# A change to a kernel

A Trainium2 kernel in Tile. Each change is traced through the code before it is run; then its result is given, and at the end why.

## The inputs

From the reference program:

~~~python
D_MODEL = 1024
BATCH = 1
SEQ = 1024
DEPTH = 1
CHUNK = 64
W_LRU = D_MODEL
LRU_HEADS = 16
LRU_HEAD_DIM = W_LRU // LRU_HEADS
CONV_WIDTH = 4
LRU_C = 8.0
W_POOL = D_MODEL
POOL_WINDOWS = (2, 4, 8, 16)
POOL_GROUPS = len(POOL_WINDOWS)
POOL_GROUP_DIM = W_POOL // POOL_GROUPS
LN_EPS = 1e-5
DEEPNORM_ALPHA = (2.0 * DEPTH) ** 0.25
DEEPNORM_BETA = (8.0 * DEPTH) ** -0.25
IN_WIDTH = 2 * W_LRU + 2 * W_POOL + 2 * D_MODEL
kernel_name = "hybrid_rglru_multiscale_pool_gated"
_drawn_inputs = setup_inputs
def setup_inputs(seed: int = 0) -> dict:
    key = jax.random.key(seed)
    ks = jax.random.split(key, 20)
    f32 = jnp.float32
    x = jax.random.normal(ks[0], (BATCH, SEQ, D_MODEL), f32)
    w_in = jax.random.normal(ks[1], (DEPTH, D_MODEL, IN_WIDTH), f32) * D_MODEL ** -0.5
    b_in = 0.01 * jax.random.normal(ks[2], (DEPTH, IN_WIDTH), f32)
    conv_w = jax.random.normal(ks[3], (DEPTH, CONV_WIDTH, W_LRU), f32) * CONV_WIDTH ** -0.5
    conv_b = 0.01 * jax.random.normal(ks[4], (DEPTH, W_LRU), f32)
    w_rgate = jax.random.normal(ks[5], (DEPTH, LRU_HEADS, LRU_HEAD_DIM, LRU_HEAD_DIM), f32) * LRU_HEAD_DIM ** -0.5
    b_rgate = 0.01 * jax.random.normal(ks[6], (DEPTH, W_LRU), f32)
    w_igate = jax.random.normal(ks[7], (DEPTH, LRU_HEADS, LRU_HEAD_DIM, LRU_HEAD_DIM), f32) * LRU_HEAD_DIM ** -0.5
    b_igate = 0.01 * jax.random.normal(ks[8], (DEPTH, W_LRU), f32)
    a_c = jax.random.uniform(ks[9], (DEPTH, W_LRU), f32, 0.9, 0.999)
    sig = a_c ** (1.0 / LRU_C)
    lru_lambda = jnp.log(sig) - jnp.log1p(-sig)
    w_pool = jax.random.normal(ks[10], (DEPTH, POOL_GROUPS, POOL_GROUP_DIM, POOL_GROUP_DIM), f32) * POOL_GROUP_DIM ** -0.5
    b_pool = 0.01 * jax.random.normal(ks[11], (DEPTH, W_POOL), f32)
    pool_scale = 1.0 + 0.1 * jax.random.normal(ks[12], (DEPTH, W_POOL), f32)
    w_proj_a = jax.random.normal(ks[13], (DEPTH, W_LRU, D_MODEL), f32) * (W_LRU ** -0.5 * DEEPNORM_BETA)
    w_proj_b = jax.random.normal(ks[14], (DEPTH, W_POOL, D_MODEL), f32) * (W_POOL ** -0.5 * DEEPNORM_BETA)
    w_out = jax.random.normal(ks[15], (DEPTH, D_MODEL, D_MODEL), f32) * (D_MODEL ** -0.5 * DEEPNORM_BETA)
    b_out = 0.01 * jax.random.normal(ks[16], (DEPTH, D_MODEL), f32)
    ln_gain = 1.0 + 0.02 * jax.random.normal(ks[17], (DEPTH, D_MODEL), f32)
    ln_bias = 0.02 * jax.random.normal(ks[18], (DEPTH, D_MODEL), f32)
    return {"x": x, "w_in": w_in, "b_in": b_in, "conv_w": conv_w, "conv_b": conv_b,
            "w_rgate": w_rgate, "b_rgate": b_rgate, "w_igate": w_igate, "b_igate": b_igate,
            "lru_lambda": lru_lambda, "w_pool": w_pool, "b_pool": b_pool, "pool_scale": pool_scale,
            "w_proj_a": w_proj_a, "w_proj_b": w_proj_b, "w_out": w_out, "b_out": b_out,
            "ln_gain": ln_gain, "ln_bias": ln_bias}
def setup_inputs(seed=0):
    import zlib
    import numpy as np
    out = dict(_drawn_inputs(seed))
    spreads = {}
    factors = {'b_in': 8.0,
     'conv_b': 8.0,
     'w_rgate': 2.686,
     'b_rgate': 200.0,
     'b_igate': 200.0,
     'b_pool': 8.0,
     'pool_scale': 6.966,
     'b_out': 6.838,
     'ln_gain': 23.812,
     'ln_bias': 24.028}
    for name, (base, spread) in spreads.items():
        noise = np.random.default_rng([zlib.crc32(name.encode()), seed]).standard_normal(out[name].shape)
        drawn = base * np.exp(spread * noise) if base else spread * noise
        out[name] = __import__('jax').numpy.asarray(drawn.astype(out[name].dtype))
    for name, factor in factors.items():
        out[name] = (out[name] * factor).astype(out[name].dtype)
    return out
~~~

## The kernel

This version passes the check below.

~~~python
from contextlib import ExitStack
import concourse.bass as bass
import concourse.tile as tile
from concourse import mybir
from concourse._compat import with_exitstack
F32 = mybir.dt.float32
F32R = mybir.dt.float32r
AF = mybir.ActivationFunctionType
ALU = mybir.AluOpType
P = 128
S = 1024
D = 1024
NK = D // P
H = 512
ALPHA = 2.0 ** 0.25
LRU_C = 8.0
EPS = 1e-5
WINDOWS = (2, 4, 8, 16)
PAD = 16
WARM = 8
NW = 14
NWORK = 10
FIRST = 100000
AHEAD = 500
C_BIN = 0
C_CONVB = 48
C_CONVW = 56
C_BR = 88
C_BI = 96
C_LAM = 104
C_BP = 112
C_PS = 120
NPC = 128
@with_exitstack
def layer_kernel(ctx: ExitStack, tc: tile.TileContext, xq, x, w_in, par, wg, w_pool, wpa, wpb, w_out, rows, out):
    nc = tc.nc
    def pool(name, bufs, space=None):
        kw = {} if space is None else {"space": space}
        return ctx.enter_context(tc.tile_pool(name=name, bufs=bufs, **kw))
    const = pool("const", 1)
    xpool = pool("xpool", 28)
    wpool = pool("wpool", NW)
    kpool = pool("kpool", NWORK)
    epool = pool("epool", 4)
    gpool = pool("gpool", 2)
    psum = pool("psum", 8, bass.MemoryType.PSUM)
    dram = pool("dram", 8, bass.MemoryType.DRAM)
    def xt(name, dt=F32R, shape=(P, 2, H)):
        return xpool.tile(list(shape), dt, tag="x", name=name)
    def wt(name, dt=F32R, shape=(P, 2, H)):
        return wpool.tile(list(shape), dt, tag="w", name=name)
    def kt(name, dt=F32, w=S):
        return kpool.tile([P, w], dt, tag="k", name=name)
    def et(name):
        return epool.tile([P, H], F32, tag="e", name=name)
    def bank(name):
        return psum.tile([P, H], F32, tag="ps", name=name)
    ctx.enter_context(tc.manual_schedule(engines={mybir.EngineType.PE, mybir.EngineType.Pool}))
    HALF = [slice(0, H), slice(H, S)]
    V, A = nc.vector, nc.scalar
    par_sb = const.tile([P, NPC], F32, name="par_sb")
    def pcol(base, c):
        return par_sb[:, base + c:base + c + 1]
    def split(raw, hi, lo):
        A.copy(hi, raw)
        V.tensor_tensor(lo, raw, hi.bitcast(F32), ALU.subtract)
    def passes(ps, w, m, first, last):
        (wh, wl), (mh, ml) = w, m
        for i, (a, b) in enumerate(((wh, mh), (wh, ml), (wl, mh))):
            nc.tensor.matmul(ps, a, b, start=first and i == 0, stop=last and i == 2, skip_group_check=True)
    KQ = 4
    class Weights:
        def __init__(self, name, w1, w2):
            self.name, self.out, self.tiles = name, {}, {}
            self.ra, self.rb = wt(f"ra_{name}", F32), wt(f"rb_{name}", F32)
            nc.sync.dma_start(self.ra, w1)
            nc.sync.dma_start(self.rb, w2)
        def pair(self, tag, js):
            hi, lo = self.tiles[tag] = wt(f"{tag}h_{self.name}"), wt(f"{tag}l_{self.name}")
            for i, j in enumerate(js):
                self.out[j] = (hi[:, i, :], lo[:, i, :])
            return hi, lo
        def split(self, tag, raw, js):
            split(raw, *self.pair(tag, js))
        def sums67(self):
            ra, rb = self.ra, self.rb
            self.p23, self.p14 = wt(f"p23_{self.name}", F32), wt(f"p14_{self.name}", F32)
            V.tensor_tensor(self.p14[:, 0, :], rb[:, 0, :], rb[:, 1, :], ALU.add)
            V.tensor_tensor(self.p23[:, 0, :], self.p14[:, 0, :], ra[:, 0, :], ALU.add)
            V.tensor_tensor(self.p23[:, 1, :], ra[:, 0, :], rb[:, 0, :], ALU.add)
        def sum53(self):
            V.tensor_tensor(self.p14[:, 1, :], self.p23[:, 0, :], self.ra[:, 1, :], ALU.add)
        def split4(self):
            hl = wt(f"wd_{self.name}")
            split(self.rb[:, 1, :], hl[:, 0, :], hl[:, 1, :])
            self.out[4] = (hl[:, 0, :], hl[:, 1, :])
        def step(self, js):
            if js == "12":
                self.split("wa", self.ra, (1, 2))
            elif js == "67":
                self.sums67()
                self.split("wb", self.p23, (6, 7))
            elif js == "53":
                self.sum53()
                self.split("wc", self.p14, (5, 3))
            else:
                self.split4()
    def product(ps, w, X, j, first, last):
        for q in range(KQ):
            sl = slice(q * P, (q + 1) * P)
            passes(ps, (w[j][0][:, sl], w[j][1][:, sl]), X[j][q], first and q == 0, last and q == KQ - 1)
    class Group:
        def __init__(self, name, w, X, *takes):
            self.name, self.w, self.X, self.takes = name, w, X, takes
        def mul(self, ps, j, first, last):
            product(ps, self.w, self.X, j, first, last)
        def copied(self, n, ps):
            t = et(f"{n}_{self.name}")
            with tc.high_priority(offset=FIRST):
                A.copy(t, ps)
            return t
        def take(self, i, *args):
            with tc.high_priority(offset=FIRST):
                self.takes[i](*args)
        def m1(self):
            self.a = bank(f"a_{self.name}")
            self.mul(self.a, 1, True, False)
            self.t1 = self.copied("m1", self.a)
        def m2(self):
            e = bank(f"e_{self.name}")
            self.mul(e, 2, True, True)
            self.take(0, e, self.t1)
        def m6(self):
            self.mul(self.a, 6, False, False)
            self.u2 = self.copied("u2", self.a)
        def m7(self):
            self.c = bank(f"c_{self.name}")
            self.mul(self.c, 7, True, False)
            self.t7 = self.copied("m7", self.c)
        def m5(self):
            self.mul(self.a, 5, False, False)
            self.take(3, self.a, self.t7)
        def m4(self):
            self.mul(self.c, 4, False, True)
            self.take(2, self.c, self.u2)
        def m3(self):
            self.mul(self.a, 3, False, True)
            self.take(1, self.a)
        def sums(self, between):
            self.m7()
            between()
            self.a = bank(f"a_{self.name}")
            self.mul(self.a, 6, True, False)
            self.u2 = self.copied("u2", self.a)
            self.m4()
            self.m5()
        def rest1(self):
            b = bank(f"b_{self.name}")
            self.mul(b, 1, True, True)
            self.t1 = self.copied("m1", b)
            with tc.high_priority(offset=FIRST):
                self.takes[4](self.t1)
        def rest3(self):
            self.mul(self.a, 3, False, True)
            self.take(1, self.a, self.t1)
    XA, ZA, XB, ZB, GA, GB = (8 * i for i in range(6))
    order = [("G", 0)]
    for c in range(6):
        order += [("A", c), ("G", c + 1)]
    order += [("A", 6), ("G", 7), ("A", 7)] + [("B", c) for c in range(NK)]
    def blocks_of(kind, c):
        if kind == "A":
            return XA + c, ZA + c
        if kind == "B":
            return XB + c, ZB + c
        sec = GA if c < 4 else GB
        return sec + c % 4, sec + c % 4 + 4
    def weights_steps(i):
        kind, c = order[i]
        n1, n2 = blocks_of(kind, c)
        return Weights(f"{kind}{c}", w_in[n1], w_in[n2])
    def load_group(i):
        with tc.high_priority(offset=AHEAD):
            w = weights_steps(i)
            for js in ("67", "53", "4", "12") if i >= len(order) - 2 else ("12", "67", "4", "53"):
                w.step(js)
        return w.out
    gw = {}
    def load_g(c):
        raw = gpool.tile([P, P], F32, tag="gr", name=f"gr{c}")
        hi = gpool.tile([P, P], F32R, tag="gh", name=f"gh{c}")
        lo = gpool.tile([P, P], F32R, tag="gl", name=f"gl{c}")
        nc.sync.dma_start(raw, wg[c])
        split(raw, hi, lo)
        gw[c] = hi, lo
    HEAD = [slice(0, 64), slice(64, 128)]
    LO, HI = HEAD
    sc_a = const.tile([P, 8], F32, name="sc_a")
    sc_t = const.tile([P, 8], F32, name="sc_t")
    nps = const.tile([P, 8], F32, name="nps")
    def both(t, m1):
        for sl in HALF:
            V.tensor_tensor(t[:, sl], t[:, sl], m1, ALU.add)
    y_d = {n: dram.tile([NK, P, S], F32, tag=f"y{n}", name=f"y{n}") for n in "ab"}
    def negative(c):
        return HALF[1 if c < KQ else 0]
    def store_y(n, c, y):
        nc.sync.dma_start(y_d[n][c], y)
    def summed(name, *terms):
        t = dram.tile([KQ, P, H], F32, tag=name, name=name)
        nc.gpsimd.dma_start(t, terms[0])
        for u in terms[1:]:
            add_to(t, u)
        return t
    def add_to(t, u):
        nc.gpsimd.dma_start(t, u, accum_op=ALU.add, max_dma_last_dim=2048)
    def weight_sums(n, w):
        a11, a12, a21, a22 = (w[KQ * i:KQ * i + KQ, :, KQ * k:KQ * k + KQ, :].rearrange("n p k m -> n p (k m)")
                              for i in range(2) for k in range(2))
        p1 = summed(f"p1{n}", a21, a22)
        p2 = summed(f"p2{n}", a11, p1)
        src["w", n] = {1: a11, 2: a12, 4: a22, 5: p1, 6: p2, 7: summed(f"p3{n}", a11, a21),
                       3: summed(f"p4{n}", a12, p2)}
    def input_sums1(n):
        b11, b12 = (y_d[n][0:KQ, :, sl] for sl in HALF)
        t1 = summed(f"t1{n}", b11, b12)
        src["x", n] = {1: b11, 5: t1, 7: summed(f"t3{n}", b12), 6: summed(f"t2{n}", t1), 4: summed(f"t4{n}", t1)}
    def input_sums2(n):
        b21, b22 = (y_d[n][KQ:, :, sl] for sl in HALF)
        for j in (6, 7, 4):
            add_to(src["x", n][j], b22)
        add_to(src["x", n][4], b21)
        src["x", n].update({2: b21, 3: b22})
    src = {}
    def a_outputs(c):
        xp, zt = kt(f"xp{c}", w=S + 3), kt(f"z{c}")
        V.memset(xp[:, 0:3], 0.0)
        def c11(ps, m1):
            V.scalar_tensor_tensor(xp[:, 3:3 + H], ps, pcol(C_BIN + XA, c), m1, ALU.add, ALU.add)
        def c12(ps, rest=None):
            if rest is None:
                A.activation(xp[:, 3 + H:], ps, AF.Identity, bias=pcol(C_BIN + XA, c))
            else:
                V.scalar_tensor_tensor(xp[:, 3 + H:], ps, pcol(C_BIN + XA, c), rest, ALU.add, ALU.add)
        def c21(ps, u2):
            V.tensor_tensor(zt[:, HALF[0]], ps, u2, ALU.add)
        def c22(ps, m7):
            V.tensor_tensor(zt[:, HALF[1]], ps, m7, ALU.add)
        def c2(m1):
            both(zt, m1)
        return (xp, zt), (c11, c12, c21, c22, c2)
    def a_front(c, xp, zt):
        xc = kt(f"xc{c}")
        V.tensor_scalar(xc, xp[:, 0:S], pcol(C_CONVW, 4 * c), pcol(C_CONVB, c), ALU.mult, ALU.add)
        for j in range(1, 4):
            V.scalar_tensor_tensor(xc, xp[:, j:j + S], pcol(C_CONVW, 4 * c + j), xc, ALU.mult, ALU.add)
        xh, xl = kt(f"xch{c}", F32R), kt(f"xcl{c}", F32R)
        split(xc, xh, xl)
        A.activation(zt, zt, AF.Silu, bias=pcol(C_BIN + ZA, c), scale=-1.0)
        return xc, xh, xl
    def a_gates(c, xc, xh, xl, sz):
        gh, gl = gw[c]
        if c + 1 < NK:
            load_g(c + 1)
        r, i = kt(f"r{c}"), kt(f"i{c}")
        for h in range(2):
            pg = [bank(f"ps_g{c}_{h}_{n}") for n in range(2)]
            for k, (w, m) in enumerate(((gh, xh), (gh, xl), (gl, xh))):
                for n in range(2):
                    nc.tensor.matmul(pg[n], w[HEAD[n], :], m[HEAD[n], HALF[h]], start=k == 0, stop=k == 2)
            for t, half, ps, s, cb in ((r, LO, pg[0], LO, C_BR), (r, HI, pg[1], HI, C_BR),
                                       (i, LO, pg[0], HI, C_BI), (i, HI, pg[1], LO, C_BI)):
                A.activation(t[half, HALF[h]], ps[s], AF.Sigmoid, bias=par_sb[s, cb + c:cb + c + 1])
        a = kt(f"a{c}")
        A.activation(a, r, AF.Exp, scale=sc_a[:, c:c + 1])
        t = r
        A.activation(t, r, AF.Tanh, scale=sc_t[:, c:c + 1])
        V.tensor_tensor(i, i, xc, ALU.mult)
        V.scalar_tensor_tensor(i, a, 1.0, i, ALU.add, ALU.mult)
        V.scalar_tensor_tensor(a, a, 1.0, t, ALU.add, ALU.mult)
        V.tensor_scalar(a, a, -1.0, 1.0, ALU.mult, ALU.add)
        A.activation(t, t, AF.Sqrt)
        V.tensor_tensor(i, i, t, ALU.mult)
        hs = t
        V.tensor_tensor_scan(hs, a, i, 0.0, ALU.mult, ALU.add)
        V.tensor_tensor(hs, hs, sz, ALU.mult)
        A.mul(hs[:, negative(c)], hs[:, negative(c)], -1.0)
        store_y("a", c, hs)
        if c == KQ - 1:
            input_sums1("a")
            weight_sums("a", wpa)
            weight_sums("b", wpb)
        elif c == NK - 1:
            input_sums2("a")
    sg_d = {sec: dram.tile([NK, P, S], F32, tag=f"sg{sec}", name=f"sg{sec}") for sec in (GA, GB)}
    def g_outputs(sec, d):
        t = [kt(f"sg{sec}_{d + 4 * i}") for i in range(2)]
        def done(i, h, src, scale):
            A.activation(t[i][:, HALF[h]], src, AF.Sigmoid, bias=pcol(C_BIN + sec, d + 4 * i), scale=scale)
        def c11(ps, m1):
            V.tensor_tensor(t[0][:, HALF[0]], ps, m1, ALU.add)
        def c12(ps, rest=None):
            if rest is not None:
                V.tensor_tensor(rest, ps, rest, ALU.add)
                ps = rest
            done(0, 1, ps, 1.0)
        def c21(ps, u2):
            V.tensor_tensor(t[1][:, HALF[0]], ps, u2, ALU.add)
        def c22(ps, m7):
            V.tensor_tensor(t[1][:, HALF[1]], ps, m7, ALU.add)
        def store(i):
            nc.sync.dma_start(sg_d[sec][d + 4 * i], t[i])
        def finish():
            done(0, 0, t[0][:, HALF[0]], 1.0)
            store(0)
            A.activation(t[1], t[1], AF.Sigmoid, bias=pcol(C_BIN + sec, d + 4), scale=-1.0)
            store(1)
        def plain(i, ps):
            for h in range(2):
                done(i, h, ps[h], 1.0)
            store(i)
        def c2(m1):
            both(t[1], m1)
        finish.plain = plain
        return finish, (c11, c12, c21, c22, c2)
    rcnt = const.tile([P, PAD], F32, name="rcnt")
    for t in range(PAD):
        nc.gpsimd.memset(rcnt[:, t:t + 1], 1.0 / (t + 1))
    mixed = [None] * NK
    szb = [None] * NK
    def b_outputs(c):
        xp, zt = kt(f"xbp{c}", w=S + PAD), kt(f"zb{c}")
        V.memset(xp[:, 0:PAD], 0.0)
        def c11(ps, m1):
            V.scalar_tensor_tensor(xp[:, PAD:PAD + H], ps, pcol(C_BIN + XB, c), m1, ALU.add, ALU.add)
        def c12(ps, rest=None):
            if rest is None:
                A.activation(xp[:, PAD + H:], ps, AF.Identity, bias=pcol(C_BIN + XB, c))
            else:
                V.scalar_tensor_tensor(xp[:, PAD + H:], ps, pcol(C_BIN + XB, c), rest, ALU.add, ALU.add)
        def c21(ps, u2):
            V.tensor_tensor(zt[:, HALF[0]], ps, u2, ALU.add)
        def c22(ps, m7):
            V.tensor_tensor(zt[:, HALF[1]], ps, m7, ALU.add)
        def c2(m1):
            both(zt, m1)
        return (xp, zt), (c11, c12, c21, c22, c2)
    def b_front(c, xp, zt):
        win = WINDOWS[c // 2]
        cur, step, lo = xp, 1, 0
        n = 0
        while step < win:
            nxt = kt(f"sum{n}_{c}", w=S + PAD)
            lo += step
            V.tensor_tensor(nxt[:, lo:], cur[:, lo:], cur[:, lo - step:S + PAD - step], ALU.add)
            cur, step, n = nxt, step * 2, n + 1
        m = cur[:, PAD:]
        e = win - 1
        V.tensor_tensor(m[:, 0:e], m[:, 0:e], rcnt[:, 0:e], ALU.mult)
        V.tensor_tensor(m[:, 0:e], m[:, 0:e], xp[:, PAD:PAD + e], ALU.subtract)
        V.scalar_tensor_tensor(m[:, e:], m[:, e:], 1.0 / win, xp[:, PAD + e:], ALU.mult, ALU.subtract)
        mh, ml = kt(f"mixh{c}", F32R), kt(f"mixl{c}", F32R)
        split(m, mh, ml)
        mixed[c] = (mh, ml)
        A.activation(zt, zt, AF.Silu, bias=pcol(C_BIN + ZB, c), scale=-1.0)
        szb[c] = zt
    wp = {}
    def load_wp(g):
        raw = epool.tile([P, 2, 2 * P], F32, tag="e", name=f"wpr{g}")
        hl = wt(f"wp{g}")
        nc.sync.dma_start(raw, w_pool[g].rearrange("(k p) d -> p k d", p=P))
        r2 = raw.rearrange("p k d -> p (k d)")
        split(r2, hl[:, 0, :], hl[:, 1, :])
        wp[g] = hl
    def b_pool(g):
        hl = wp[g]
        for m in range(2):
            c = 2 * g + m
            y = szb[c]
            for h in range(2):
                ps = bank(f"ps_pool{c}_{h}")
                for k in range(2):
                    sl = slice(k * 2 * P + m * P, k * 2 * P + (m + 1) * P)
                    mh, ml = mixed[2 * g + k]
                    passes(ps, (hl[:, 0, sl], hl[:, 1, sl]), (mh[:, HALF[h]], ml[:, HALF[h]]), k == 0, k == 1)
                V.scalar_tensor_tensor(y[:, HALF[h]], ps, pcol(C_BP, c), y[:, HALF[h]], ALU.add, ALU.mult)
            for sl in HALF:
                A.mul(y[:, sl], y[:, sl], nps[:, c:c + 1] if sl == negative(c) else pcol(C_PS, c))
            store_y("b", c, y)
        if g == 1:
            input_sums1("b")
    begin = ctx.enter_context(ExitStack())
    begin.enter_context(tc.manual_schedule(engines={mybir.EngineType.DVE, mybir.EngineType.Activation}))
    begin.enter_context(tc.high_priority(offset=FIRST))
    warm = kt("warm", F32R, H)
    V.memset(warm.bitcast(F32), 0.0)
    psw = bank("ps_warm")
    for i in range(WARM):
        nc.tensor.matmul(psw, warm[:, 0:P], warm, start=True, stop=True)
    first = blocks_of(*order[0])
    wr, wh, wl = [[f(f"{t}{n}") for n in range(2)] for t, f in
                  (("w0r", lambda n: wt(n, F32)), ("w0h", wt), ("w0l", wt))]
    xr = [[kt(f"xr{q}_{i}", F32) for i in range(2)] for q in range(KQ)]
    x13 = [[xt(f"x13{t}{q}") for t in "hl"] for q in range(KQ)]
    x2 = [xt(f"x2_{q}") for q in range(KQ)]
    xb = [xt(f"xb_{q}") for q in range(KQ)]
    def w0_part(t, n, a, b):
        return t[n].rearrange("p h (k m) -> p h k m", m=P)[:, :, a:b, :]
    def dma_w0(n, a, b):
        nc.sync.dma_start(w0_part(wr, n, a, b), w_in[first[n]].rearrange("p (h k) m -> p h k m", h=2)[:, :, a:b, :])
    def split_w0(n, a, b):
        split(*(w0_part(t, n, a, b) for t in (wr, wh, wl)))
    def dma_x(q, i, sl=slice(0, S)):
        nc.sync.dma_start(xr[q][i][:, sl], xq[q, i][:, sl])
    def quarter(q, kh, h):
        if kh == h:
            return x13[q][0][:, kh, :], x13[q][1][:, kh, :]
        t = x2[q] if kh else xb[q]
        return t[:, 0, :], t[:, 1, :]
    raws = {(0, 0): (0, 0), (1, 1): (0, 1), (0, 1): (1, 0), (1, 0): (1, 1)}
    def split_x(q, kh, h):
        i, p = raws[kh, h]
        split(xr[q][i][:, HALF[p]], *quarter(q, kh, h))
    ps0 = [[bank(f"ps_s{n}_{h}") for h in range(2)] for n in range(2)]
    def mm0(q, kh, h, n):
        sl = slice(q * P, (q + 1) * P)
        passes(ps0[n][h], (wh[n][:, kh, sl], wl[n][:, kh, sl]), quarter(q, kh, h),
               q == 0 and kh == h, q == KQ - 1 and kh != h)
    dma_w0(0, 0, 1)
    dma_x(0, 0, HALF[0])
    dma_w0(1, 0, 1)
    dma_x(0, 0, HALF[1])
    dma_x(0, 1, HALF[0])
    dma_x(0, 1, HALF[1])
    dma_w0(0, 1, KQ)
    dma_x(1, 0)
    dma_w0(1, 1, KQ)
    dma_x(1, 1)
    for q in range(2, KQ):
        dma_x(q, 0)
        dma_x(q, 1)
    nc.sync.dma_start(par_sb, par)
    X = {j: [None] * KQ for j in range(1, 8)}
    t13, t24 = [None] * KQ, [None] * KQ
    for q in range(KQ):
        X[1][q], X[2][q], X[3][q] = quarter(q, 0, 0), quarter(q, 1, 0), quarter(q, 1, 1)
    x57 = [[xt(f"x57{t}{q}") for t in "hl"] for q in range(KQ)]
    x64 = [[xt(f"x64{t}{q}") for t in "hl"] for q in range(KQ)]
    for q in range(KQ):
        for i, (a, b) in enumerate(((5, 6), (7, 4))):
            X[a][q] = (x57[q][0][:, i, :], x57[q][1][:, i, :])
            X[b][q] = (x64[q][0][:, i, :], x64[q][1][:, i, :])
    def hi(raw, t):
        A.copy(t, raw)
    def lo(raw, t, u):
        V.tensor_tensor(u, raw, t.bitcast(F32), ALU.subtract)
    def sum57(q):
        t13[q] = xt(f"t13_{q}", F32)
        r = xr[q][0].rearrange("p (i s) -> p i s", i=2)
        V.tensor_tensor(t13[q], r, xr[q][1][:, HALF[0]].unsqueeze(1).to_broadcast((P, 2, H)), ALU.subtract)
    def hi57(q):
        hi(t13[q], x57[q][0])
    def lo57(q):
        lo(t13[q], *x57[q])
    def sum6(q):
        t24[q] = wt(f"t24_{q}", F32)
        V.scalar_tensor_tensor(t24[q][:, 0, :], t13[q][:, 0, :], -1.0, xr[q][0][:, HALF[1]], ALU.mult, ALU.subtract)
    def sum4(q):
        V.scalar_tensor_tensor(t24[q][:, 1, :], t24[q][:, 0, :], -1.0, xr[q][1][:, HALF[1]], ALU.mult, ALU.subtract)
    def hi64(q, i):
        hi(t24[q][:, i, :], x64[q][0][:, i, :])
    def lo64(q, i):
        lo(t24[q][:, i, :], *(t[:, i, :] for t in x64[q]))
    def parts(q, between=None):
        r = xr[q][0].rearrange("p (i s) -> p i s", i=2)
        todo = [(r, *x13[q])] + [(xr[q][raws[p][0]][:, HALF[raws[p][1]]], *quarter(q, *p)) for p in ((0, 1), (1, 0))]
        if between is not None:
            split(*todo.pop(0))
            between()
        for raw, t, u in todo:
            hi(raw, t)
        for raw, t, u in todo:
            lo(raw, t, u)
        for kh, h in ((0, 0), (1, 1), (0, 1), (1, 0)):
            for n in range(2):
                mm0(q, kh, h, n)
    def each(f, qs, *a):
        for q in qs:
            f(q, *a)
    split_w0(0, 0, 1)
    for kh, h in ((0, 0), (1, 1), (0, 1), (1, 0)):
        split_x(0, kh, h)
        mm0(0, kh, h, 0)
        if kh == h == 0:
            split_w0(1, 0, 1)
        mm0(0, kh, h, 1)
    split_w0(0, 1, KQ)
    parts(1, lambda: split_w0(1, 1, KQ))
    w = weights_steps(1)
    lower, upper = (0, 1), (2, 3)
    each(sum57, lower)
    parts(2)
    each(hi57, lower)
    each(lo57, lower)
    parts(3)
    hi(w.ra, w.pair("wa", (1, 2))[0])
    each(sum57, upper)
    lo(w.ra, *w.tiles["wa"])
    w.sums67()
    w.sum53()
    each(hi57, upper)
    each(lo57, upper)
    w.split("wc", w.p14, (5, 3))
    w.split("wb", w.p23, (6, 7))
    each(sum6, lower)
    each(sum6, upper)
    outs = g_outputs(GA, 0)[0]
    tiles0, takes0 = a_outputs(0)
    g = Group("A0", w.out, X, *takes0)
    f5 = bank("f_A0")
    each(hi64, lower, 0)
    g.m1()
    g.m2()
    outs.plain(0, ps0[0])
    g.mul(f5, 5, True, False)
    t5 = g.copied("m5", f5)
    outs.plain(1, ps0[1])
    each(lo64, lower, 0)
    w.split4()
    g.m7()
    g.mul(f5, 3, False, True)
    each(hi64, upper, 0)
    each(lo64, upper, 0)
    V.tensor_tensor(t5, t5, g.t7, ALU.add)
    each(sum4, lower)
    each(hi64, lower, 1)
    each(lo64, lower, 1)
    each(sum4, upper)
    g.m6()
    each(hi64, upper, 1)
    each(lo64, upper, 1)
    g.take(1, f5, g.u2)
    g.take(3, g.a, t5)
    g.m4()
    begin.close()
    lam = par_sb[:, C_LAM:C_LAM + 8]
    sp = const.tile([P, 8], F32, name="sp")
    y = const.tile([P, 8], F32, name="sp_y")
    z = const.tile([P, 8], F32, name="sp_z")
    z2 = const.tile([P, 8], F32, name="sp_z2")
    acc = const.tile([P, 8], F32, name="sp_acc")
    nl = const.tile([P, 8], F32, name="sp_nl")
    nc.vector.tensor_scalar(nl, lam, -1.0, None, ALU.mult)
    nc.vector.tensor_tensor(y, lam, nl, ALU.min)
    nc.scalar.activation(y, y, AF.Exp)
    nc.vector.tensor_scalar(z, y, 2.0, None, ALU.add)
    nc.vector.reciprocal(z, z)
    nc.vector.tensor_tensor(z, z, y, ALU.mult)
    nc.vector.tensor_tensor(z2, z, z, ALU.mult)
    nc.vector.memset(acc, 2.0 / 19.0)
    for n in range(17, 0, -2):
        nc.vector.tensor_tensor(acc, acc, z2, ALU.mult)
        nc.vector.tensor_scalar(acc, acc, 2.0 / n, None, ALU.add)
    nc.vector.tensor_tensor(acc, acc, z, ALU.mult)
    nc.vector.scalar_tensor_tensor(sp, nl, 0.0, acc, ALU.max, ALU.add)
    nc.vector.tensor_scalar(nps, par_sb[:, C_PS:C_PS + 8], -1.0, None, ALU.mult)
    nc.vector.tensor_scalar(sc_a, sp, -LRU_C, None, ALU.mult)
    nc.vector.tensor_scalar(sc_t, sp, 0.5 * LRU_C, None, ALU.mult)
    load_g(0)
    prev_m3 = prev_end = None
    due, last, ends, W = {}, [], [], {}
    for i in range(1, len(order)):
        kind, c = order[i]
        if i + 1 < len(order):
            W[i + 1] = load_group(i + 1)
        if kind == "B" and c % 2 == 1:
            load_wp(c // 2)
        if i == 1:
            tiles = tiles0
        elif kind == "A":
            tiles, takes = a_outputs(c)
        elif kind == "B":
            tiles, takes = b_outputs(c)
        else:
            finish, takes = g_outputs(GA if c < 4 else GB, c % 4)
        if i > 1:
            g = Group(f"{kind}{c}", W.pop(i), X, *takes)
        def between():
            for f in due.pop(i, []):
                f()
            if prev_m3:
                prev_m3()
            if prev_end:
                prev_end()
        if i == 1:
            prev_m3 = None
        elif i >= len(order) - 2:
            g.sums(between)
            prev_m3 = None
            last.append(g)
        else:
            g.m1()
            g.m7()
            between()
            g.m6()
            g.m2()
            g.m4()
            g.m5()
            if kind == "B" and order[i - 1][0] == "A":
                for f in due.pop(i + 1, []):
                    f()
            prev_m3 = g.m3
        if kind == "A":
            def prev_end(c=c, tiles=tiles, i=i):
                front = a_front(c, *tiles)
                due.setdefault(i + 2, []).append(lambda: a_gates(c, *front, tiles[1]))
        elif kind == "B":
            def prev_end(c=c, tiles=tiles, i=i):
                b_front(c, *tiles)
                if c % 2 == 1:
                    due.setdefault(i + 2, []).append(lambda: b_pool(c // 2))
        else:
            prev_end = finish
        if i >= len(order) - 2:
            ends.append(prev_end)
            prev_end = None
    merge = ctx.enter_context(ExitStack())
    merge.enter_context(tc.manual_schedule(engines={mybir.EngineType.DVE, mybir.EngineType.Activation, mybir.EngineType.SP}))
    merge.enter_context(tc.high_priority(offset=FIRST))
    steps = [(n, j) for n in "ab" for j in (1, 2, 6, 7, 5, 4, 3)]
    ops, sgs = {}, {}
    def load(i):
        if i >= len(steps):
            return
        n, j = steps[i]
        ops[i] = []
        for t in "xw":
            for k in range(2):
                raw = wt(f"{t}{n}{j}r{k}", F32)
                nc.sync.dma_start(raw, src[t, n][j][2 * k:2 * k + 2].rearrange("g p c -> p g c"))
                ops[i].append((raw,))
    def cast(i, k):
        if i >= len(steps):
            return
        raw, = ops[i][k]
        high, low = ops[i][k] = [xt(f"o{p}{i}_{k}") for p in "hl"]
        if k >= 2 and steps[i][1] in (2, 6):
            A.mul(high, raw, -1.0)
            V.scalar_tensor_tensor(low, raw, -1.0, high.bitcast(F32), ALU.mult, ALU.subtract)
        else:
            split(raw, high, low)
    DONE = {2: (0, 0), 5: (KQ, 1), 4: (KQ, 0), 3: (0, 1)}
    def load_sg(i):
        if i >= len(steps) or steps[i][1] not in DONE:
            return
        n, j = steps[i]
        d, h = DONE[j]
        sgs[i] = []
        for k in range(2):
            t = xt(f"sgl{n}{j}_{k}", F32)
            nc.sync.dma_start(t, sg_d[GA if n == "a" else GB][d + 2 * k:d + 2 * k + 2, :, HALF[h]].rearrange("g p c -> p g c"))
            sgs[i] += [t[:, 0, :], t[:, 1, :]]
    sums, mh, ml = {}, {}, {}
    HOMES = {2: (kt, kt), 5: (kt, xt), 4: (xt, wt), 3: (xt, xt)}
    def of(t, d, h):
        return t[d // 2, h][:, d % 2, :]
    def split_m(j, d, h):
        if d % 2 == 0:
            for k, t in enumerate((mh, ml)):
                f = HOMES[j][k]
                t[d // 2, h] = f(f"m{k}{d}{h}", F32R) if f is not kt else f(f"m{k}{d}{h}", F32R).rearrange("p (g s) -> p g s", g=2)
        sign = 1.0 if d < KQ else -1.0
        A.mul(of(mh, d, h), of(sums, d, h), sign)
        V.scalar_tensor_tensor(of(ml, d, h), of(sums, d, h), sign, of(mh, d, h).bitcast(F32), ALU.mult, ALU.subtract)
    wo = {}
    def load_wo(e, k):
        raw = et(f"wor{e}_{k}")
        nc.sync.dma_start(raw, w_out[k * P:(k + 1) * P, e * H:(e + 1) * H])
        hl = wt(f"wo{e}_{k}") if e == 0 else xt(f"wo{e}_{k}")
        split(raw, hl[:, 0, :], hl[:, 1, :])
        wo[e, k] = (hl[:, 0, :], hl[:, 1, :])
    load(0)
    load(1)
    parts6 = [getattr(g, f) for f in ("rest1", "m2", "rest3") for g in last]
    for k, f in enumerate(parts6):
        f()
        if k >= 2:
            cast(0, k - 2)
    ends[0]()
    banks, later = {}, []
    def flush():
        while later:
            later.pop(0)()
    for i, (n, j) in enumerate(steps):
        load_sg(i + 1)
        load(i + 2)
        if (n, j) == ("a", 7):
            b_pool(3)
            input_sums2("b")
        if j == 1:
            a, c, m1, um = [[None] * KQ for _ in range(4)]
        X_, W_ = ([(hi_[:, k, :], lo_[:, k, :]) for hi_, lo_ in ops[i][o:o + 2] for k in range(2)] for o in (0, 2))
        for g in range(KQ):
            if j == 1:
                a[g] = bank(f"pa_{n}{g}")
            elif j == 7:
                c[g] = bank(f"pc_{n}{g}")
            ps = a[g] if j in (1, 6, 5, 3) else c[g] if j != 2 else bank(f"pe_{n}{g}")
            for q in range(KQ):
                sl = slice(q * P, (q + 1) * P)
                passes(ps, (W_[g][0][:, sl], W_[g][1][:, sl]), X_[q],
                       j in (1, 2, 7) and q == 0, j in (2, 4, 3) and q == KQ - 1)
            cast(i + 1, g)
            if j == 1:
                m1[g] = et(f"m1_{n}{g}")
                A.copy(m1[g], ps)
            elif j == 6:
                um[g] = kt(f"um_{n}{g}")
                A.copy(um[g][:, HALF[0]], ps)
            elif j == 7:
                A.copy(um[g][:, HALF[1]], ps)
            if j in DONE:
                d, h = DONE[j]
                d += g
                if j == 3:
                    t, u = ps, et(f"c12_{n}{g}") if n == "b" else None
                else:
                    t = u = m1[g] if j == 2 else um[g][:, HALF[h]]
                    V.tensor_tensor(t, ps, t, ALU.add)
                if n == "a":
                    if d % 2 == 0:
                        sums[d // 2, h] = xt(f"m{d}{h}", F32)
                    V.tensor_tensor(of(sums, d, h), t, sgs[i][g], ALU.mult)
                else:
                    V.tensor_tensor(u, t, sgs[i][g], ALU.mult)
                    if j == 3:
                        V.tensor_tensor(of(sums, d, h), of(sums, d, h), u, ALU.add)
                        split_m(j, d, h)
                    else:
                        add_to(of(sums, d, h), u)
                        flush()
                        later.append(lambda j=j, d=d, h=h: split_m(j, d, h))
            if n == "b" and j in (6, 7):
                load_wo(0, (0 if j == 6 else KQ) + g)
        if n == "a" and j == 1:
            ends[1]()
        if n == "b" and j == 3:
            flush()
    merge.close()
    for k in range(NK):
        load_wo(1, k)
    rb = []
    for i in range(3):
        t = xt(f"row{i}", F32, (P, S))
        nc.sync.dma_start(t, rows[i:i + 1, :].to_broadcast((P, D)))
        rb.append(t)
    b_row, g_row, be_row = rb
    zt, stats = [], []
    for s in range(NK):
        t = xt(f"z{s}", F32, (P, S))
        nc.sync.dma_start(t, x[s * P:(s + 1) * P, :])
        V.scalar_tensor_tensor(t, t, ALPHA, b_row, ALU.mult, ALU.add)
        zt.append(t)
        stats.append(const.tile([P, 4 if s == NK - 1 else 2, 6], F32, name=f"stats{s}"))
    eps = const.tile([P, 1], F32, name="eps")
    nc.gpsimd.memset(eps, EPS)
    def o_mm(ps, s, e, ks, sl=slice(0, H)):
        for k in ks:
            wh, wl = (w[:, sl] for w in wo[e, k])
            h, c = divmod(s * P, H)
            a, b = (of(t, k, h)[:, c:c + P] for t in (mh, ml))
            for i, (l, r) in enumerate(((a, wh), (a, wl), (b, wh))):
                nc.tensor.matmul(ps, l, r, start=(k == 0 and i == 0), stop=(k == NK - 1 and i == 2))
    def o_evac(ps, s, lo, hi):
        w = D // stats[s].shape[1]
        nc.vector.tensor_tensor(zt[s][:, lo:hi], ps, zt[s][:, lo:hi], ALU.add)
        for c in range(lo, hi, w):
            nc.vector.bn_stats(stats[s][:, c // w, :], zt[s][:, c:c + w])
    def o_norm(s):
        mv = const.tile([P, 2], F32, name=f"mv{s}")
        sd = const.tile([P, 1], F32, name=f"sd{s}")
        nc.vector.bn_aggr(mv, stats[s])
        nc.scalar.activation(sd, mv[:, 1:2], AF.Sqrt, bias=eps)
        sls = [slice(e * H, (e + 1) * H) for e in range(2)]
        for sl in sls:
            nc.vector.scalar_tensor_tensor(zt[s][:, sl], zt[s][:, sl], mv[:, 0:1], g_row[:, sl], ALU.subtract, ALU.mult)
        nc.vector.reciprocal(sd, sd)
        for sl in sls:
            nc.vector.scalar_tensor_tensor(zt[s][:, sl], zt[s][:, sl], sd, be_row[:, sl], ALU.mult, ALU.add)
            nc.sync.dma_start(out[s * P:(s + 1) * P, sl], zt[s][:, sl])
    for s in range(NK):
        ps = bank(f"ps_o{s}_0")
        o_mm(ps, s, 0, range(NK))
        o_evac(ps, s, 0, H)
    for s in range(NK - 1):
        ps = bank(f"ps_o{s}_1")
        o_mm(ps, s, 1, range(NK))
        o_evac(ps, s, H, D)
        o_norm(s)
    s = NK - 1
    for w in (slice(0, H // 2), slice(H // 2, H)):
        ps = bank(f"ps_o{s}_1_{w.start}")[:, 0:H // 2]
        o_mm(ps, s, 1, range(NK), w)
        o_evac(ps, s, H + w.start, H + w.stop)
    o_norm(s)
def kernel(x, w_in, b_in, conv_w, conv_b, w_rgate, b_rgate, w_igate, b_igate, lru_lambda, w_pool, b_pool,
           pool_scale, w_proj_a, w_proj_b, w_out, b_out, ln_gain, ln_bias):
    import numpy as np
    import concourse.bacc as bacc
    from concourse.bass_utils import run_bass_kernel_spmd
    f = np.float32
    x2 = np.asarray(x)[0]
    def blocks(w):
        w = np.asarray(w)
        return np.ascontiguousarray(w.reshape(NK, P, -1, P).transpose(2, 1, 0, 3))
    def cols(v):
        return np.asarray(v).reshape(-1, P).T
    par = np.zeros((P, NPC), f)
    par[:, C_BIN:C_BIN + 48] = cols(b_in[0])
    par[:, C_CONVB:C_CONVB + 8] = cols(conv_b[0])
    par[:, C_CONVW:C_CONVW + 32] = np.asarray(conv_w[0]).reshape(4, NK, P).transpose(2, 1, 0).reshape(P, 32)
    par[:, C_BR:C_BR + 8] = cols(b_rgate[0])
    par[:, C_BI:C_BI + 8] = np.roll(cols(b_igate[0]), 64, axis=0)
    par[:, C_LAM:C_LAM + 8] = cols(lru_lambda[0])
    par[:, C_BP:C_BP + 8] = cols(b_pool[0])
    par[:, C_PS:C_PS + 8] = cols(pool_scale[0])
    wr, wi = (np.asarray(w[0]).reshape(NK, 2, 64, 64) for w in (w_rgate, w_igate))
    wg = np.ascontiguousarray(np.concatenate(
        [np.concatenate([wr[:, 0], wi[:, 0]], axis=2), np.concatenate([wi[:, 1], wr[:, 1]], axis=2)], axis=1))
    rows = np.stack([np.asarray(b_out[0]), np.asarray(ln_gain[0]), np.asarray(ln_bias[0])])
    xt = x2.T.reshape(2, 4, P, 2, H)
    xq = np.stack([np.stack([xt[0, :, :, 0], xt[1, :, :, 1]], axis=2), np.stack([xt[0, :, :, 1], xt[1, :, :, 0]], axis=2)], axis=1)
    arrays = {
        "xq": np.ascontiguousarray(xq).reshape(4, 2, P, S),
        "x": np.ascontiguousarray(x2),
        "w_in": blocks(w_in[0]),
        "par": par,
        "wg": wg,
        "w_pool": np.ascontiguousarray(w_pool[0]),
        "wpa": blocks(w_proj_a[0]),
        "wpb": blocks(w_proj_b[0]),
        "w_out": np.ascontiguousarray(w_out[0]),
        "rows": rows,
    }
    nc = bacc.Bacc("TRN2", target_bir_lowering=False, num_devices=1, dynamic_dma_scratch_size=2048)
    args = [nc.dram_tensor(f"in_{n}", a.shape, mybir.dt.from_np(a.dtype), kind="ExternalInput").ap()
            for n, a in arrays.items()]
    o = nc.dram_tensor("out_0", (S, D), F32, kind="ExternalOutput")
    with tile.TileContext(nc) as tc:
        layer_kernel(tc, *args, o.ap())
    r = run_bass_kernel_spmd(nc, [{f"in_{n}": a for n, a in arrays.items()}], core_ids=[0])
    return r.results[0]["out_0"].reshape(1, S, D)
~~~

## The check

Each version is built for the chip and then run in the instruction-level simulator with its race detector on. The run must end, and the outputs must be finite and agree with the reference within bounds. A version can fail by a data race, a semaphore race, a deadlock, NaN or inf, wrong values, a read of memory that it has not written, or a refusal by the build. The simulator fills memory that was never written with NaN and refuses most reads of bytes that still belong to an earlier tile. Tile gives a tile its slot at its first write; tiles of one tag take their slots in the order in which the code first writes them, while other ready work may be reordered; a deadlock over slots is found when the kernel is built.

## Change 1, to the kernel above

~~~diff
--- before.py
+++ after.py
@@ -359,6 +359,8 @@
         V.tensor_tensor(m[:, 0:e], m[:, 0:e], rcnt[:, 0:e], ALU.mult)
         V.tensor_tensor(m[:, 0:e], m[:, 0:e], xp[:, PAD:PAD + e], ALU.subtract)
         V.scalar_tensor_tensor(m[:, e:], m[:, e:], 1.0 / win, xp[:, PAD + e:], ALU.mult, ALU.subtract)
+        return m
+    def b_front2(c, m, zt):
         mh, ml = kt(f"mixh{c}", F32R), kt(f"mixl{c}", F32R)
         split(m, mh, ml)
         mixed[c] = (mh, ml)
@@ -616,13 +618,13 @@
                 due.setdefault(i + 2, []).append(lambda: a_gates(c, *front, tiles[1]))
         elif kind == "B":
             def prev_end(c=c, tiles=tiles, i=i):
-                b_front(c, *tiles)
+                b_front2(c, b_front(c, *tiles), tiles[1])
                 if c % 2 == 1:
                     due.setdefault(i + 2, []).append(lambda: b_pool(c // 2))
         else:
             prev_end = finish
         if i >= len(order) - 2:
-            ends.append(prev_end)
+            ends.append((c, *tiles))
             prev_end = None
     merge = ctx.enter_context(ExitStack())
     merge.enter_context(tc.manual_schedule(engines={mybir.EngineType.DVE, mybir.EngineType.Activation, mybir.EngineType.SP}))
@@ -686,15 +688,14 @@
         f()
         if k >= 2:
             cast(0, k - 2)
-    ends[0]()
-    banks, later = {}, []
+    later = []
     def flush():
         while later:
             later.pop(0)()
     for i, (n, j) in enumerate(steps):
         load_sg(i + 1)
         load(i + 2)
-        if (n, j) == ("a", 7):
+        if (n, j) == ("a", 4):
             b_pool(3)
             input_sums2("b")
         if j == 1:
@@ -711,11 +712,17 @@
                 passes(ps, (W_[g][0][:, sl], W_[g][1][:, sl]), X_[q],
                        j in (1, 2, 7) and q == 0, j in (2, 4, 3) and q == KQ - 1)
             cast(i + 1, g)
+            if n == "a" and j in (6, 7):
+                c_, xp_, zt_ = ends[0 if j == 6 else 1]
+                if g == 0:
+                    m_ = b_front(c_, xp_, zt_)
+                elif g == 3:
+                    b_front2(c_, m_, zt_)
             if j == 1:
                 m1[g] = et(f"m1_{n}{g}")
                 A.copy(m1[g], ps)
             elif j == 6:
-                um[g] = kt(f"um_{n}{g}")
+                um[g] = wt(f"um_{n}{g}", F32, (P, S)) if n == "a" else kt(f"um_{n}{g}")
                 A.copy(um[g][:, HALF[0]], ps)
             elif j == 7:
                 A.copy(um[g][:, HALF[1]], ps)
@@ -742,8 +749,6 @@
                         later.append(lambda j=j, d=d, h=h: split_m(j, d, h))
             if n == "b" and j in (6, 7):
                 load_wo(0, (0 if j == 6 else KQ) + g)
-        if n == "a" and j == 1:
-            ends[1]()
         if n == "b" and j == 3:
             flush()
     merge.close()
~~~

### Trace

1. The diff, hunk by hunk:
 - `b_front` is cut after `m` is formed and now returns `m`. A new `b_front2` takes the `mixh`/`mixl` split, the `mixed[c]` entry, the Silu on `zt` and `szb[c]` (tag "k").
 - `prev_end` for "B" calls both halves. `ends` now stores `(c, xp, zt)` tuples instead of functions.
 - `ends[0]()` before the merge loop is removed, and so is the name `banks`.
 - `b_pool(3)` and `input_sums2("b")` move from the start of step ("a", 7) to the start of step ("a", 4) (tag "ps", tag "w" through `wp[3]`, DRAM `y_d["b"]`).
 - In steps a6 and a7, `b_front` runs at g = 0 and `b_front2` at g = 3.
 - `um[g]` for n = "a" moves from tag "k" to tag "w", shape (P, S).
 - `ends[1]()` after step a1 is removed.

2. Names. Do the tuples hold the right groups? `order` has 24 entries: B0 is index 16, B6 is 22 and B7 is 23. `i >= len(order) - 2` gives `ends[0] = (6, xp, zt)` and `ends[1] = (7, xp, zt)`. The loop later rebinds `c` to a list, but the new call uses `c_`, and `b_front` takes `c` as a parameter. `m_` is set at g = 0 and read at g = 3 of the same step. `banks` has no other reader; `bank` is a different name. All of this closes.

3. Production before use. `b_pool(3)` reads `mixed[6]`, `mixed[7]`, `szb[6]`, `szb[7]` and `wp[3]`. With the step order 1, 2, 6, 7, 5, 4, 3, `b_front2(6)` runs in step index 2 and `b_front2(7)` in index 3. `b_pool(3)` runs in index 5, after both. `load_wp(3)` ran at i = 23. Closed.

4. `src` keys. `load(i + 2)` first needs `src["x", "b"][1]` at i = 5 (steps[7] = b1), and `input_sums1("b")` set it at g == 1. `src["x", "b"][2]` is needed by `load(8)` at i = 6, and `input_sums2("b")` has set it in i = 5. Key 6 (b6, index 9) is loaded at i = 7. No KeyError and no missing term. Closed.

5. Tag "w", 14 slots. Does `um` overflow it? Each step's load opens four raws, and `cast(i + 1, g)` is the last reader of one raw per g.
 - Entering a6: raws of index 3 (4), `wp3` (1), then load(4) (4) = 9. At each g one raw goes and one `um` comes, so it stays 9.
 - a7: load(5) gives 13, falling to 9 through the casts.
 - a5: load(6) gives 13, then 9.
 - a4: load(7) gives 13. `wp3` ends with `b_pool(3)`, and `um` ends in the a4 evacuations.
 The peak of 13 fits 14. Size: (P, S) F32 is 4 KiB per partition, the same as (P, 2, H). Closed.

6. Tag "k", 10 slots. Before a6: `xp6, z6, xp7, z7` = 4. `b_front(6)` with win = 16 makes four sums, of which two live at once: 6. After `b_front2(6)`: `z6, mixh6, mixl6, xp7, z7` = 5. `b_front(7)` reaches 7. After `b_front2(7)`: 6, all held until `b_pool(3)`. No "a" step opens another "k" tile. In b the tag holds `um` (4) plus the `split_m` tiles for j = 2 (4) and j = 5 (2), which is 10, after the B tiles have gone. Closed.

7. PSUM, tag "ps", `psum = pool("psum", 8, ...)`. A `bank` is [P, 512] F32 = 2 KiB; the Trainium skill's PSUM page gives eight such banks per partition, so the pool is all of PSUM. Which banks are live when `b_pool(3)` runs now?
 - Step a1: `a[g] = bank(f"pa_{n}{g}")` for g = 0..3. `ps = a[g] if j in (1, 6, 5, 3)`, so each is used until step a3, index 6.
 - Step a2: `pe_a0..3`, one per g, each evacuated in the same g by `V.tensor_tensor(t, ps, t, ALU.add)`.
 - Step a7: `c[g] = bank(f"pc_{n}{g}")` for g = 0..3. `else c[g]` is used again in step a4, index 5.
 - Start of a4: `pa_a0..3` still await the a3 matmuls and reads; `pc_a0..3` still await the a4 matmuls and reads. That is 4 + 4 = 8, with no slot free.

8. What does `b_pool(3)` ask for at that point? Its first trip, m = 0, c = 6, h = 0: `ps = bank("ps_pool6_0")`, then `passes(ps, ...)`. That first matmul is the tile's first write and needs a ninth slot.

9. Can another instruction free a slot first? `b_pool(3)` stands ahead of `for g in range(KQ)` in step a4. The instructions that end `pc_a0` are the a4 matmuls and `V.tensor_tensor(t, ps, t, ALU.add)` on their result. The ones that end `pa_a0` are in step a3. Both sets of matmuls are PE instructions later in the code, and `tc.manual_schedule(engines={PE, Pool})` is open over the whole kernel, so PE keeps code order. The pool matmul waits for a bank, the bank waits for a4 or a3 matmuls, and these wait behind the pool matmul. The cycle closes.

10. Does the old place show the same count? At the start of a7 only `pa_a0..3` were live, the `pe` banks being read within a2, so four banks were free for `ps_pool6_0, 6_1, 7_0, 7_1`. The move past a7 is what uses up those four. In the new place the count is 8 of 8 on every schedule, because `pa` and `pc` must carry partial sums across the call.

11. Remaining places. `store_y("b", 6)` on the SP queue follows load(7), and the loads needed by `cast(6, g)` were issued a step earlier, so SP adds no cycle of its own. The new DVE and ACT instructions of `b_front`/`b_front2` read only SBUF tiles written before.

12. Weighing. Names, `src` keys and the "w" and "k" slots close. The PSUM slots do not: eight open accumulation banks, and a ninth asked for by an earlier PE instruction than any that could release one. This is certain on every schedule and comes before any value is produced. The forecast is a deadlock over PSUM slots, found when the kernel is built.

Verdict before the run: it deadlocks (chance of passing: 3 in 100).

### Result

The version deadlocked.

~~~text
DeadlockException: Deadlock detected!
Tile ps_pool6_0_4503 (needed by I-4504, InstMatmult from kernel.py::70) is waiting for a slot of tag 'ps' of pool 'psum' (bufs=8); all of that tag's slots are held by pa_a0_4047, pa_a1_4066, pa_a2_4085, pa_a3_4104, pc_a0_4317, pc_a1_4346, pc_a2_4364, pc_a3_4382.
If the tiles on a line above must be live at the same time, raise bufs= for their tag or give some of them another tag.
  line 854, in kernel: with tile.TileContext(nc) as tc:
~~~

## Trying a fix

Steps 7 to 9 found this fault: I-4504 is the first matmul into `ps_pool6_0`, refused while `pa_a0..3` and `pc_a0..3` fill `bufs=8`. The call needs a place after the a4 evacuations, yet before the next iteration's `load(8)` reads `src["x", "b"][2]`.

~~~diff
--- before.py
+++ after.py
@@ -696,7 +696,4 @@
         load_sg(i + 1)
         load(i + 2)
-        if (n, j) == ("a", 4):
-            b_pool(3)
-            input_sums2("b")
         if j == 1:
             a, c, m1, um = [[None] * KQ for _ in range(4)]
@@ -750,4 +747,7 @@
             if n == "b" and j in (6, 7):
                 load_wo(0, (0 if j == 6 else KQ) + g)
+        if (n, j) == ("a", 4):
+            b_pool(3)
+            input_sums2("b")
         if n == "b" and j == 3:
             flush()
~~~

After the a4 evacuations the four `pc` banks can be released; four `pa` banks plus four pool banks make eight. `load(8)` still follows `input_sums2("b")`. `wp3` lasts through a4, where tag "w" peaks at 13 of 14; tag "k" holds 6 until the pool and 10 later. The stores precede `load(8)` on SP without a cycle. The main risk is another slot conflict that the build has not reached yet. Chance of passing: 88 in 100.

The patched version passed the check.

The run confirms that the patch cures the slot fault and that the outputs stay within bounds; the patched version was not run on a chip. It gives up the call's place ahead of the a4 matmuls. "The call needs a place after the a4 evacuations" is too strong: each pool bank is read before the next opens, so the one bank freed at g = 0 of a4 would do.

## Why change 1 failed

Where PE keeps code order, a block may open a PSUM bank only if a slot is free or an instruction ahead of it on PE, with its evacuation, frees one. The rule comes from `psum = pool("psum", 8, ...)` and from `tc.manual_schedule`, which covers PE over the whole kernel. Before the change the call stood at the start of a7, ahead of the `pc` banks, so four slots were free.

On a chip. The build stops while the instructions are being ordered, so no program exists and nothing reaches a chip.

The trace in hindsight. The forecast was right, and step 7 decided it by counting "4 + 4 = 8, with no slot free"; steps 8 and 9 add the waiting tile and the PE order. Recounted, steps 5 and 6 hold: tag "w" peaks at 13 of 14 while it holds `um`, and tag "k" peaks at 7 in the "a" steps and 10 in b. The deadlock alone settled nothing about values or about slots first written after it. The patched version keeps the step order, `um` in "w" and the tuples in `ends`, and its pass supports steps 2 to 6, with the call and the end of `wp3` at the end of a4 instead of its start.

To carry over. When a block that opens PSUM banks is moved among steps that carry partial sums, count the accumulators open at the new place against the pool's `bufs`, and check whether a later instruction on the same ordered engine is the one that frees them.
